# A change to a kernel

A Trainium2 kernel in Tile. Each change is traced through the code before it is run; then its result is given, and at the end why.

## The inputs

From the reference program:

~~~python
D_MODEL = 1024
BATCH = 1
SEQ = 512
DEPTH = 2
GRID_W = 64
CTX_LEN = 256
Q_BLOCK = 128
ROPE_THETA = 10000.0
EPS = 1e-6
N_MOD = 6
N_BRANCH = 3
CONV_DIM = 512
CONV_WIDTH = 31
MLA_HEADS = 8
MLA_Q_RANK = 384
MLA_KV_RANK = 256
MLA_NOPE = 64
MLA_ROPE = 32
MLA_V = 64
MLA_QK = MLA_NOPE + MLA_ROPE
GQA_HEADS = 8
GQA_KV_HEADS = 2
GQA_HEAD_DIM = 64
GQA_GROUP = GQA_HEADS // GQA_KV_HEADS
D_FF = 2816
FFN_CONV_WIDTH = 3
MLA_SCALE = MLA_QK ** -0.5
GQA_SCALE = GQA_HEAD_DIM ** -0.5
SECTION_WIDTHS = (2 * CONV_DIM, MLA_Q_RANK, MLA_KV_RANK, MLA_ROPE,
                  GQA_HEADS * GQA_HEAD_DIM, GQA_KV_HEADS * GQA_HEAD_DIM, GQA_KV_HEADS * GQA_HEAD_DIM,
                  N_BRANCH * D_MODEL)
IN_COLS = 2 * CONV_DIM + MLA_Q_RANK + MLA_KV_RANK + MLA_ROPE + (GQA_HEADS + 2 * GQA_KV_HEADS) * GQA_HEAD_DIM + N_BRANCH * D_MODEL
kernel_name = 'hybrid_conv_mla_gqa_dit_trunk'
~~~

The reference program's inputs, by name, type and shape:

~~~text
x: float32 [1, 512, 1024]
c: float32 [1, 1024]
ctx: float32 [1, 256, 1024]
c_ctx: float32 [1024]
w_mod: float32 [2, 1024, 6144]
b_mod: float32 [2, 6144]
g_norm1: float32 [2, 1024]
g_norm2: float32 [2, 1024]
w_in: float32 [2, 1024, 5536]
b_gate: float32 [2, 3072]
conv_dw_w: float32 [2, 31, 512]
conv_dw_b: float32 [2, 512]
conv_ln_g: float32 [2, 512]
conv_ln_b: float32 [2, 512]
w_conv_out: float32 [2, 512, 1024]
g_q_a: float32 [2, 384]
w_q_b: float32 [2, 384, 768]
g_kv_a: float32 [2, 256]
w_kv_b: float32 [2, 256, 1024]
g_mla_q: float32 [2, 96]
g_mla_k: float32 [2, 96]
w_mla_o: float32 [2, 512, 1024]
g_gqa_q: float32 [2, 64]
g_gqa_k: float32 [2, 64]
w_gqa_o: float32 [2, 512, 1024]
w_out: float32 [2, 1024, 1024]
w_up: float32 [2, 1024, 5632]
ffn_dw_w: float32 [2, 3, 5632]
ffn_dw_b: float32 [2, 5632]
w_down: float32 [2, 2816, 1024]
~~~

## The kernel

This version passes the check below. Parts that the changes do not touch are left out, as marked.

~~~python
from collections import deque
from contextlib import ExitStack
import concourse.bass as bass
import concourse.tile as tile
from concourse import mybir
from concourse._compat import with_exitstack
F32 = mybir.dt.float32
F32R = mybir.dt.float32r
I32 = mybir.dt.int32
AF = mybir.ActivationFunctionType
ALU = mybir.AluOpType
# ... lines 12 to 17 stand in the diff
QK, NOPE, ROPE = 96, 64, 32
DFF = 2816
KF = DFF // 128
GROUPS = [6, 6, 5, 5]
EPS = 1e-6
MLA_SCALE = QK ** -0.5
GQA_SCALE = NOPE ** -0.5
RAW_BUFS, SPLIT_BUFS, BIG_BUFS, HALF_BUFS = 4, 4, 42, 11
LAG = 4
PUMP = (1, 2, 4, 5)
POOL_LO = (2, 5)
DVE_HI, DVE_LO = (0,), (3,)
V_BMOD, V_GN1, V_GN2, V_BG = 0, 48, 56, 64
V_CW, V_CB, V_LG, V_LB = 88, 212, 216, 220
V_GQA, V_GKVA, V_FW, V_FB, V_N = 224, 227, 229, 361, 405
G_MQ, G_MK, G_GQ, G_GK = 0, 96, 192, 256
XS, CS = (0, NX, 0), (NX, NCTX, 1)
XA, XB = (0, NX // 2, 0), (NX // 2, NX // 2, 0)
class Step:
    def __init__(self, blocks, fn, budget):
        self.blocks, self.fn, self.budget = blocks, fn, budget
class Feeder:
    def __init__(self, blocks, load, split):
        self.blocks, self.load, self.split = blocks, load, split
# ... lines 42 to 78 left out
def trunk_kernel(ctx: ExitStack, tc: tile.TileContext, x_t, ctx_t, cc, vec, grow, ident, rope,
# ... lines 80 to 82 left out
    def nm(s):
        uid[0] += 1
        return f"{s}_{uid[0]}"
    const = ctx.enter_context(tc.tile_pool(name="const", bufs=1))
    rawp = ctx.enter_context(tc.tile_pool(name="rawp", bufs=RAW_BUFS))
    hip = ctx.enter_context(tc.tile_pool(name="hip", bufs=SPLIT_BUFS))
    lop = ctx.enter_context(tc.tile_pool(name="lop", bufs=SPLIT_BUFS))
    bigp = ctx.enter_context(tc.tile_pool(name="bigp", bufs=BIG_BUFS))
    pp = ctx.enter_context(tc.tile_pool(name="pp", bufs=HALF_BUFS))
    smp = ctx.enter_context(tc.tile_pool(name="smp", bufs=12))
    psp = ctx.enter_context(tc.tile_pool(name="psp", bufs=8, space=bass.MemoryType.PSUM))
# ... lines 94 to 100 stand in the diff
        return smp.tile([128, 48], F32, tag="sm", name=nm(s))
    def psum(s):
        return psp.tile([128, 512], F32, tag="ps", name=nm(s))
    def dram(s, shape, dt=F32):
        return drp.tile(shape, dt, name=nm(s))
    mm = nc.tensor.matmul
    dma = nc.sync.dma_start
    act = nc.scalar.activation
    V, P = nc.vector, nc.gpsimd
    def cpA(o, i, scale=1.0):
        act(out=o, in_=i, func=AF.Copy, scale=scale)
    def cpV(o, i):
        V.tensor_copy(out=o, in_=i)
    def tt(e, o, a, b, op):
        e.tensor_tensor(out=o, in0=a, in1=b, op=op)
    def stt(o, a, s, b, op0, op1):
        V.scalar_tensor_tensor(out=o, in0=a, scalar=s, in1=b, op0=op0, op1=op1)
    def f(ap):
        return ap.bitcast(F32)
    def warm(func):
# ... lines 121 to 133 stand in the diff
    x_d = [dram("xd", [128, T]) for _ in range(KD)]
    cv_d = [[[dram("cvd", [128, T]) for _ in range(2)] for _ in range(4)] for _ in range(L)]
    og_d = [[[dram("ogd", [128, T]) for _ in range(2)] for _ in range(4)] for _ in range(L)]
# ... lines 137 to 143 stand in the diff
    def WP(ap, n):
        return (ap, n, True, True)
    def R(ap, n):
        return (ap, n, False)
    def wload(blk):
        ap, n = blk[:2]
        r = rawp.tile([128, 1024], F32, tag="raw", name=nm("raw"))
        dma(r[:, 0:n], ap)
        return r
    def wsplit(blk, r):
        n = blk[1]
        hi = hip.tile([128, 1024], F32R, tag="hi", name=nm("hi"))
        lo = lop.tile([128, 1024], F32R, tag="lo", name=nm("lo"))
        cpA(hi[:, 0:n], r[:, 0:n])
# ... lines 158 to 175 stand in the diff
            (wh, wl), (ah, al) = wts[k], acts[k]
            for j, (w, a) in enumerate(((wh, ah), (wh, al), (wl, ah))):
                for p, (c0, cn, _) in pss:
                    mm(p[:, 0:cn], lhsT=w, rhs=a[:, c0:c0 + cn],
                       start=(k == 0 and j == 0), stop=(k == n - 1 and j == 2))
    def ktiles(b, k0, n, m=128):
        hi, lo = b
# ... lines 183 to 200 left out
        for _, p in rsqrt_parts(z, n):
# ... lines 202 to 212 left out
    def bcast(o, r, t0, nt, cp=None):
# ... lines 214 to 223 left out
        def add(self, srcs):
            fresh = [s for s in srcs if s[1] not in self.seen]
            rest = [s for s in srcs if s[1] in self.seen]
            for s, c0, n in fresh:
                act(out=self.acc[:, c0:c0 + n], in_=s, func=AF.Square)
                self.seen.add(c0)
            if rest:
                sq = big("sq")
                for s, c0, n in rest:
                    act(out=sq[:, c0:c0 + n], in_=s, func=AF.Square)
                    tt(V, self.acc[:, c0:c0 + n], self.acc[:, c0:c0 + n], sq[:, c0:c0 + n], ALU.add)
    class Norm:
# ... lines 236 to 240 left out
        def sums(self, ci):
            c0, n, _ = self.chunks[ci]
            self.r[ci] = rstd(colsum(self.ss.acc, c0 // 128, n // 128), n // 128, D)
        def spread(self, ci):
            c0, n, _ = self.chunks[ci]
# ... lines 246 to 248 left out
        def apply(self, ci, ks=range(KD), flush=None):
            l = self.l
            c0, n, s = self.chunks[ci]
# ... lines 252 to 303 left out
    def mod_tail(l, r, m):
# ... lines 305 to 311 left out
        if r in (0, 2):
# ... lines 313 to 315 left out
            stt(am[l][i][:], mods[l][:, o:o + 8, :], 1.0,
                vm[l][:, g:g + 8].unsqueeze(2).to_broadcast([128, 8, 2]), ALU.add, ALU.mult)
    def mod_step(l, r, kt):
        def fn(b):
            if kt == 0:
# ... lines 321 to 327 stand in the diff
                cpA(m[:], p[:])
                bgq.append(None)
                bgq.append((0.5, lambda: mod_tail(l, r, m)))
        add([R(w_mod[(l * 3 + r - 1) * 16 + kt * 2 + h], 1024) for h in range(2)], fn)
    m0 = {}
    def mod_load(j):
        m0[j] = [big("m0") for _ in range(3)]
        for i, t in enumerate(m0[j]):
            n = min(T, 2 * D - i * T)
            dma(t[:, 0:n], w_m0[j, :, i * T:i * T + n])
    def mod_mm(j):
# ... lines 339 to 345 stand in the diff
        return m
    def mod_fin(j, m):
        q, t = psum("modT"), small("modr")
        for c in range(2):
            nc.tensor.transpose(q[:, c * 128:(c + 1) * 128], m[:, c * 128:(c + 1) * 128], idn[:])
        tv, md = t[:, 0:4].rearrange("p (c s) -> p c s", c=2), mods[0][:, j:j + 9:8, :]
        V.tensor_reduce(out=tv, in_=q[:, 0:256].rearrange("p (c g x) -> p c x g", c=2, g=4)[:, :, 0:2, :],
                        axis=AX.X, op=ALU.add)
        tt(V, md, tv, vm[0][:, V_BMOD + j:V_BMOD + j + 9:8].unsqueeze(2).to_broadcast([128, 2, 2]), ALU.add)
        stt(am[0][0][:, j, :], mods[0][:, KD + j, :], 1.0,
# ... lines 356 to 358 left out
        for _ in range(n):
            if bg:
                mod_step(*bg.pop(0))
    st = {}
    def setup():
# ... lines 364 to 369 left out
        dma(cct[:], cc)
        mod_load(0)
        dma(idn[:], ident)
        dma(vm[0][:], vec[0, :, 0:V_BG])
        V.memset(ones[:], 1.0)
        dma(ones_d.rearrange("o (p w) -> (o p) w", w=128), ones[0:T // 128, :])
        V.memset(cs[:], 0.0)
        for m in mxs:
            P.memset(m[:], 0.0)
        st["n1"] = Norm(0, 0, st["X"], [XS, CS])
        n1 = st["n1"] = Norm(0, 0, st["X"], [XS, CS])
        for k in range(KD):
# ... lines 382 to 388 stand in the diff
        st["spread"] = lambda: bcast(n1.rb, n1.r[0], 0, T // 128, cpV)
    def layer(l):
        last = l == L - 1
        qseg = [XS] if last else [XS, CS]
        aseg = [XS, CS]
        n2seg = [XA, XB] if last else [XS, CS]
# ... lines 395 to 412 stand in the diff
            sg = big("sg")
            for p, s in pg:
                act(out=sg[:, s[0]:s[0] + s[1]], in_=p[:, 0:s[1]], func=AF.Sigmoid)
# ... lines 416 to 442 stand in the diff
            tiles = [[(psum("gl"), s) for s in qseg] for _ in range(4)]
            def done(i):
                (glu_a if i % 2 else glu_g)(i // 2, tiles[i])
# ... lines 446 to 449 left out
        def glu_first(b):
            n1, ws = st["n1"], [ktiles(x, 0, KD) for x in b]
            tiles = [[(psum("gl"), s) for s in qseg] for _ in range(4)]
            feeder.kept = list(range(feeder.n_take - 4, feeder.n_take))
# ... lines 454 to 460 stand in the diff
                def fn(_):
                    if j + 3 < KD:
                        mod_load(j + 3)
                    else:
                        feeder.limit = 1 << 30
                    m = mod_mm(j)
                    gemm(tiles[0], ws[0], n1.H, [j - 1])
                    mod_fin(j, m)
                    for ci in range(2):
                        n1.apply(ci, [j], ci == 1)
                    rest(j - 1)
# ... lines 472 to 498 left out
        for j in range(2, 4):
# ... lines 500 to 508 left out
            add([W(w_a[l, 2 * j + 1], 1024)], afn, bud)
        def latent(k, key, segs, gcol, blk):
            def fn(b):
                pz = [(psum("z"), s) for s in segs]
                gemm(pz, ktiles(b[0], 0, KD), st["H"])
                hi, lo = big("zh", F32R), big("zl", F32R)
                g = vcol(gcol + k)
                if k == 0:
                    st[key + "ss"] = SumSq()
                    st[key] = []
                for p, s in pz:
                    c = slice(s[0], s[0] + s[1])
                    act(out=hi[:, c], in_=p[:, 0:s[1]], func=AF.Copy, scale=g)
# ... lines 522 to 528 stand in the diff
        for i in range(2):
            latent(i, "kva", aseg, V_GKVA, 11 + i)
        def tok(wsrc, nb, kper, ncols, nt, evac, pre=None, tb=None):
            acc = {}
            for bi in range(nb):
                def fn(b, bi=bi):
                    H = st["H"]
                    hi, lo = b[0]
                    if bi == 0:
                        acc["p"] = [psum("tk") for _ in range(nt)]
                    if bi == 1 and pre:
                        pre()
                    kk = [k for k in range(bi * kper, min(KD, (bi + 1) * kper))]
                    for t in range(nt):
                        p, tc_ = acc["p"][t], slice(t * 128, (t + 1) * 128)
                        for i, k in enumerate(kk):
                            w = slice(i * ncols, (i + 1) * ncols)
                            hh, hl = H[k][0][:, tc_], H[k][1][:, tc_]
                            for q, (a, ww) in enumerate(((hh, hi[:, w]), (hh, lo[:, w]), (hl, hi[:, w]))):
                                mm(p[:, 0:ncols], lhsT=a, rhs=ww, start=(k == 0 and q == 0),
                                   stop=(k == KD - 1 and q == 2))
                        if bi == nb - 1:
                            evac(t, p)
                n = min(kper, KD - bi * kper) * ncols
                add([W(wsrc(bi, n), n)], fn, tb[bi] if tb else bud)
        def lat_rstd():
            st["rqa"] = rstd(colsum(st.pop("qass").acc, 0, nq), nq, 384)
            st["rkva"] = rstd(colsum(st.pop("kvass").acc, 0, 6), 6, 256)
        def kkv_evac(t, p):
            if t == 0:
                st["gt"] = [big("gt") for _ in range(6)]
            c = cpV if t == 5 else cpA
            c(kr[:, t, :], p[:, 0:32])
            c(st["gt"][t][:, 512:768], p[:, 32:288])
# ... lines 563 to 572 stand in the diff
            v5 = v.rearrange("p t (a b e) -> p t a b e", a=2, b=2)
            s5 = rp[:, :, ROPE:2 * ROPE].rearrange("p t (a b e) -> p t a b e", a=2, b=2)
            for a in range(2):
                for bb in range(2):
                    tt(P, tv[:, :, a, bb, :], v5[:, :, a, 1 - bb, :], s5[:, :, a, bb, :], ALU.mult)
            tt(P, v, v, rp[:, :, 0:ROPE], ALU.mult)
            tt(P, v, v, tmp[:, 0:4 * ROPE].rearrange("p (t e) -> p t e", t=4), ALU.add)
        def rope_tok(e, v, nh, dim, t, off):
            q4 = dim // 4
            rp = st["rp"][:, t * 192:(t + 1) * 192]
            c = rp[:, off:off + dim]
            s = rp[:, off + dim:off + 2 * dim]
            tmp = half("rt")
# ... lines 586 to 594 left out
        def head_ss(view, nh, hd, dst):
            sq = half("hs") if nh * hd <= 512 else big("hs")
            sv = sq[:, 0:nh * hd].rearrange("p (h e) -> p h e", h=nh)
            act(out=sv, in_=view, func=AF.Square)
            V.tensor_reduce(out=dst, in_=sv, axis=AX.X, op=ALU.add)
        def qproj(b):
            qa = st["qa"]
            Q = [big("qm") for _ in range(nq)]
            for t in range(nq):
                p = [psum("qp") for _ in range(2)]
                for k in range(3):
                    hh, hl = qa[k][0][:, t * 128:(t + 1) * 128], qa[k][1][:, t * 128:(t + 1) * 128]
                    hi, lo = b[k]
                    for q, (a, w) in enumerate(((hh, hi), (hh, lo), (hl, hi))):
                        for i in range(2):
                            mm(p[i][:, 0:384], lhsT=a, rhs=w[:, i * 384:(i + 1) * 384],
                               start=(k == 0 and q == 0), stop=(k == 2 and q == 2))
                for i in range(2):
                    (cpA if i else cpV)(Q[t][:, i * 384:(i + 1) * 384], p[i][:, 0:384])
# ... lines 614 to 620 stand in the diff
            def a(t):
# ... lines 622 to 628 stand in the diff
                cpV(r3[:, 0:n].rearrange("p (t h) -> p t h", h=8),
                    st["rqa"][:, 0:nq].unsqueeze(2).to_broadcast([128, nq, 8]))
                v = small("qv")
                tt(V, v[:, :n], ss[0][:, :n], r3[:, :n], ALU.mult)
                tt(V, v[:, :n], v[:, :n], r3[:, :n], ALU.mult)
                V.tensor_scalar(v[:, :n], v[:, :n], 1.0 / QK, EPS, op0=ALU.mult, op1=ALU.add)
                y[0] = rsqrt(v, n)
# ... lines 636 to 642 stand in the diff
                    if t < 4:
                        rope_tok(V, qv[:, :, NOPE:QK], 8, ROPE, t, 0)
                return fn
            bgq.extend((0.9, a(t)) for t in range(nq))
            bgq.append((3.4, b))
            bgq.extend((2.8, c(t)) for t in range(nq))
            g_post()
        def g_post():
            for (c0, nh, g0, ts_) in ((512, 2, G_GK, 6), (0, 8, G_GQ, nq)):
                n = ts_ * nh
                ss, y = [None], [None]
                def view(t, c0=c0, nh=nh):
                    return st["gt"][t][:, c0:c0 + nh * 64].rearrange("p (h e) -> p h e", h=nh)
                def a(t, nh=nh, ss=ss, view=view):
                    def fn():
                        if t == 0:
                            ss[0] = small("gss")
                        head_ss(view(t), nh, 64, ss[0][:, t * nh:(t + 1) * nh])
# ... lines 661 to 665 left out
                def c(t, nh=nh, g0=g0, y=y, view=view):
                    def fn():
                        qv = view(t)
                        for h in range(nh):
                            stt(qv[:, h, :], qv[:, h, :], y[0][:, t * nh + h:t * nh + h + 1], gg[:, g0:g0 + 64],
                                ALU.mult, ALU.mult)
                        if t < 4:
                            rope_tok(V, qv, nh, 64, t, 64)
# ... lines 674 to 677 left out
            def gv_split():
                vg = []
                for i in range(3):
                    a = big("vg", F32R)
                    for e in range(2):
# ... lines 683 to 686 left out
                        cpA(v3[:, :, 0:64], s3)
                        cpA(v3[:, :, 64:65], ones[:, 0:2].unsqueeze(2))
                        tt(V, a[:, o + 130:o + 258].rearrange("p (h e) -> p h e", e=64), s3, f(v3[:, :, 0:64]),
                           ALU.subtract)
# ... lines 691 to 693 left out
        def ln_start(_):
            acc = [st.pop(("cv", j)) for j in range(4)]
# ... lines 696 to 716 stand in the diff
            def e():
                z["rb"] = big("lrb")
                bcast(z["rb"], z["r"], 0, nq)
# ... lines 720 to 732 stand in the diff
                def fn():
                    for i, t in enumerate(z.pop(("o", j))):
                        dma(cv_d[l][j][i][:, :nT], f(t[:, :nT]))
                return fn
            bgq.append((2.6, a))
            bgq.extend((None, None))
            bgq.append((0.1, b))
            bgq.extend((2.1, c(j)) for j in range(4))
            bgq.extend((None, None))
            bgq.append((2.6, d))
            bgq.extend((None, None))
            bgq.append((0.1, e))
# ... lines 745 to 748 left out
            bgq.extend([None, (0, spill(2)), None, (0, spill(3))])
        def gate_spill():
            for d, o in st.get("gs", []):
                dma(d, o)
            st["gs"] = []
        def gate(i):
            br, m = i % 3, i // 3
            def fn(b):
                gate_spill()
                pz = [(psum("gt"), s) for s in qseg]
                gemm(pz, ktiles(b[0], 0, KD), st["H"])
                for p, s in pz:
# ... lines 761 to 767 stand in the diff
        for i in range(24):
            gate(i)
            if i < 22:
                bg_step()
        def attn_pre(_):
            st.pop("H"), st.pop("ln")
            gate_spill()
        add([], attn_pre)
        def kvproj(b):
# ... lines 777 to 781 left out
            K = [big("km") for _ in range(6)]
            VT = []
            for t in range(6):
                pk, pv = psum("pk"), psum("pv")
                for p, c0 in ((pk, 0), (pv, 512)):
                    for k in range(2):
                        hh, hl = kva[k][0][:, t * 128:(t + 1) * 128], kva[k][1][:, t * 128:(t + 1) * 128]
                        hi, lo = b[k]
# ... lines 790 to 796 stand in the diff
                v3 = va[:, 0:520].rearrange("p (h e) -> p h e", e=65)
                p3 = pv.rearrange("p (h e) -> p h e", e=64)
                act(out=v3[:, :, 0:64], in_=p3, func=AF.Copy, scale=r[:, t:t + 1])
                cpA(v3[:, :, 64:65], ones[:, 0:8].unsqueeze(2))
                stt(va[:, 520:712].rearrange("p (h e) -> p h e", e=64), p3[:, 0:3, :], r[:, t:t + 1],
                    f(v3[:, 0:3, 0:64]), ALU.mult, ALU.subtract)
                o = 320 * (t % 2)
                stt(vc_[:, o:o + 320].rearrange("p (h e) -> p h e", e=64), p3[:, 3:8, :], r[:, t:t + 1],
                    f(v3[:, 3:8, 0:64]), ALU.mult, ALU.subtract)
                VT.append((va, vc_, o))
                A.prologue(t + 1)
            st["K"], st["VT"] = K, VT
            k_post()
        add([W(w_kvb[l, k], 1024) for k in range(2)], kvproj)
        def k_post():
            K, r = st["K"], st["rkva"]
            z = {}
            def a(t):
# ... lines 815 to 821 stand in the diff
                sr, sq = small("krs"), half("krq")
                z["sr"] = sr
# ... lines 824 to 826 left out
                tt(P, kr[:], kr[:], gg[:, G_MK + NOPE:G_MK + QK].unsqueeze(1).to_broadcast([128, 6, ROPE]), ALU.mult)
                rope_kr()
                st.pop("rp")
            def b1():
                r3, s3, v = small("rkb"), small("skb"), small("kv")
# ... lines 832 to 834 left out
                tt(V, v[:], z["ss"][:], r3[:], ALU.mult)
                tt(V, v[:], v[:], r3[:], ALU.mult)
                tt(V, v[:], v[:], s3[:], ALU.add)
                V.tensor_scalar(v[:], v[:], 1.0 / QK, EPS, op0=ALU.mult, op1=ALU.add)
            def b2():
# ... lines 840 to 846 stand in the diff
                def rope():
                    tt(P, kv[:, :, NOPE:QK], kr[:, t, :].unsqueeze(1).to_broadcast([128, 8, ROPE]),
                       z["y"][:, yt].unsqueeze(2).to_broadcast([128, 8, ROPE]), ALU.mult)
                return [(0.4, nope), (0.4, rope)]
            bgq.extend((0.6, a(t)) for t in range(6))
            bgq.extend([(0.6, b), (0.8, b1)] + rsqrt_parts(z, 48) + [(0.2, b2)])
            for t in range(6):
                bgq.extend(c(t))
        def transp(dst, src, t0, n, rows):
            p = psum("tp")
            for i in range(n):
                nc.tensor.transpose(p[0:rows, i * 128:(i + 1) * 128], src(t0 + i), idn[:])
            dst(p, slice(t0 * 128, (t0 + n) * 128), n * 128)
        class Head:
# ... lines 861 to 873 left out
            def mcat(self, x):
                mx = mxs[0 if x else 1]
                n = 4 if x else 2
                mv = mx.rearrange("p (a b) -> p a b", b=32)[:, 0:n, 0]
# ... lines 878 to 880 left out
                else:
                    cpV(mv, m3[:, :, 0])
# ... lines 883 to 889 stand in the diff
        class GHead(Head):
            scale = GQA_SCALE
            def __init__(self, h):
                self.idx = self.h = h
                self.kv = h // 4
            def trans_a(self):
                h, kv = self.h, self.kv
                if h % 4 == 0:
                    kk, kl = big("kk", F32R), big("kl", F32R)
                    def ksrc(t):
                        return st["gt"][t][:, 512 + 64 * kv:576 + 64 * kv]
                    def kdst(p, c, n):
                        cpA(kk[0:64, c], p[0:64, 0:n])
                        tt(V, kl[0:64, c], p[0:64, 0:n], f(kk[0:64, c]), ALU.subtract)
# ... lines 904 to 910 stand in the diff
                h = self.h
                qs, q2 = big("qs", F32R), big("q2", F32R)
# ... lines 913 to 915 left out
                def dst(p, c, n):
                    cpA(qs[0:64, c], p[0:64, 0:n])
                    tt(V, qs[64:128, c], p[0:64, 0:n], f(qs[0:64, c]), ALU.subtract)
                transp(dst, src, 0, 4, 64)
                if not last:
                    transp(dst, src, 4, 2, 64)
                dma(f(q2[0:64, :nT]), f(qs[0:64, :nT]))
# ... lines 923 to 928 left out
            def v(self, t):
                a, o = st["vg"][t]
                kv = self.kv
                return a[:, o + 65 * kv:o + 65 * kv + 65], a[:, o + 130 + 64 * kv:o + 194 + 64 * kv]
        class MHead(Head):
            scale = MLA_SCALE
            def __init__(self, h):
                self.idx, self.h = h + 8, h
            def mk(self, srct, hi, lo, nt):
                def src(t):
                    return srct[t][:, self.h * QK:(self.h + 1) * QK]
                def dst(p, c, n):
                    cpA(hi[0:QK, c], p[0:QK, 0:n])
                    tt(V, lo[0:QK, c], p[0:QK, 0:n], f(hi[0:QK, c]), ALU.subtract)
                transp(dst, src, 0, 4, QK)
                if nt > 4:
# ... lines 945 to 951 stand in the diff
                self.mk(st["Q"], self.qh, self.ql, nq)
            def maxq(self, t):
                return self.qh[0:QK, t * 128:(t + 1) * 128], self.kh[0:QK, :]
            def mrow(self, c):
                return self.qh[96:97, c]
            def passes(self, kc, qc):
                return ((self.kh[0:QK, kc], self.ql[0:QK, qc]), (self.kl[0:QK, kc], self.qh[0:QK, qc]),
                        (self.kh[0:97, kc], self.qh[0:97, qc]))
# ... lines 960 to 964 left out
        class Attention:
# ... lines 966 to 1008 left out
            def pv(self, hd, u, pr):
                t, x = u
                _, hi, lo = pr
# ... lines 1012 to 1094 left out
            def run(self, _):
# ... lines 1096 to 1098 left out
                for g in range(len(seq) + LAG):
# ... lines 1100 to 1126 left out
                    if 2 <= h < 16:
                        if last and i == 0:
                            self.norm2(h - 2)
                        if i == (3 if last else 2) and not (last and h == 15):
                            self.norm3(h - 2)
                        if i == (4 if last else 3) and not (last and h == 15):
                            self.norm4(h - 2)
                    if last and h == 16 and i == 0:
                        self.norm3(13)
                    if last and h == 16 and i == 2:
                        self.norm4(13)
# ... lines 1138 to 1147 stand in the diff
                    if h == 13 and i == nu - 1:
                        st.pop("Q"), st.pop("K")
# ... lines 1150 to 1179 left out
        def merge_a(m):
            def fn(b):
                if m == 0:
                    st["mg"] = []
                if m + 1 < KD:
                    gates_a(m + 1)
                if m > 0:
                    gates_b(m)
                g = st.pop(("ga", m))
                tot = big("mt")
                for i, (br, acts) in enumerate(((0, st["cvo"]), (2, st["ogo"]))):
                    pss = [(psum("bx"), s) for s in qseg]
                    gemm(pss, ktiles(b[0], 4 * i, 4), acts)
                    if (m, i) == (0, 0):
                        st["A"].quick_a(15)
                    tmp = tot if i == 0 else big("mu")
                    for p, s in pss:
                        c = slice(s[0], s[0] + s[1])
                        tt(V, tmp[:, c], p[:, 0:s[1]], g[br, s[2]][:, 0:s[1]], ALU.mult)
                tt(P, tot[:, :nT], tmp[:, :nT], tot[:, :nT], ALU.add)
                st["tot", m] = tot
                if m == KD - 1:
                    st.pop("cvo"), st.pop("ogo")
            add([W(w_br[l, m, :, 0:1024], 1024)], fn)
        def merge_b(m):
            def fn(b):
                g = st.pop(("gb", m))
                tot, tmp = st.pop(("tot", m)), big("mu")
                pss = [(psum("bx"), s) for s in qseg]
                gemm(pss, ktiles(b[0], 0, 4), st["om"])
                hi, lo = big("mh", F32R), big("ml", F32R)
                for p, s in pss:
                    c = slice(s[0], s[0] + s[1])
                    tt(V, tmp[:, c], p[:, 0:s[1]], g[1, s[2]][:, 0:s[1]], ALU.mult)
                    tt(V, tot[:, c], tmp[:, c], tot[:, c], ALU.add)
                    cpA(hi[:, c], tot[:, c])
                    tt(V if m == 7 else P, lo[:, c], tot[:, c], f(hi[:, c]), ALU.subtract)
                st["mg"].append((hi, lo))
                if m >= KD - 2:
                    X = st.setdefault("X", [])
                    for k in range(4 * (m - KD + 2), 4 * (m - KD + 3)):
                        t = big("x")
                        if l == 0:
                            dma(t[:, 0:NX], x_t[k * 128:(k + 1) * 128, :])
                            dma(t[:, NX:T], ctx_t[k * 128:(k + 1) * 128, :])
                        else:
                            dma(t[:, :nT], x_d[k][:, :nT])
                        X.append(t)
                if m == 0:
                    warm(AF.Silu)
                if m == KD - 1:
                    st.pop("om")
                    st["nn"] = Norm(l, 1, st["X"], n2seg)
# ... lines 1233 to 1251 left out
                def fn(b):
                    acts = st[key][:nk]
                    pz = [[(psum("pz"), s) for s in qseg] for _ in range(2)]
                    ws = [ktiles(b[i], 0, nk) for i in range(2)]
                    for i in range(2):
                        gemm(pz[i], ws[i], acts, range(nk - 1))
                    for i in range(2):
                        gemm(pz[i], ws[i], acts, [nk - 1])
                        feeder.release()
                        update(m + i, pz[i], gcol)
                        if norm:
                            st[norm].square(m + i, [0, 1])
                        after(m + i)
                    if m + 2 == KD:
                        on_end()
                add([W(wsrc(m + i), nk * 128) for i in range(2)], fn)
            def quad(m):
                def fn(b):
                    acts = st[key][:nk]
                    ws = [ktiles(b[i], 0, nk) for i in range(4)]
                    N = st[norm]
                    for ci, s in enumerate(segs):
                        for i in range(4):
                            pz = [(psum("pz"), s)]
                            gemm(pz, ws[i], acts)
                            update(m + i, pz, gcol)
                            N.square(m + i, [ci])
                            if ci == 1:
                                after(m + i)
                                if i == 0:
                                    N.sums(0)
                                if i == 1:
                                    N.spread(0)
                                    N.apply(0, range(2))
                                if i == 2:
                                    N.apply(0, range(2, 4))
                                if i == 3:
                                    N.apply(0, range(4, KD))
                                feeder.release()
                    on_end()
# ... lines 1292 to 1303 left out
        def ffn_half(j, i, pz):
            acc = big("fc")
# ... lines 1306 to 1309 left out
            for p, s in pz:
                c0, n = s[0], s[1]
                stt(acc[:, c0 + 1:c0 + n], p[:, 0:n - 1], vcol(o), acc[:, c0 + 1:c0 + n], ALU.mult, ALU.add)
            for p, s in pz:
                c0, n = s[0], s[1]
                stt(acc[:, c0:c0 + n - 1], p[:, 1:n], vcol(o + 2), acc[:, c0:c0 + n - 1], ALU.mult, ALU.add)
            return acc
        def ffn_g(j, pz):
            acc = ffn_half(j, 1, pz)
            act(out=acc[:, :nT], in_=acc[:, :nT], func=AF.Silu)
            st["fg"] = acc
        def ffn_a(j, pz):
            acc, g = ffn_half(j, 0, pz), st.pop("fg")
# ... lines 1323 to 1327 left out
        def up(j):
            if j == 0:
                def fn(b):
                    n2 = st["nn"]
                    tiles, full = [], []
                    for i in range(4):
                        if last:
                            p = psum("up")
                            tiles.append([(p[:, s[0]:s[0] + s[1]], s) for s in n2seg])
                            full.append([(p, XS)])
                        else:
                            full.append([(psum("up"), s) for s in qseg])
                            tiles.append(full[-1])
                    def done(i):
                        (ffn_a if i % 2 else ffn_g)(i // 2, full[i])
                    first_quad(b, n2, tiles, done)
                    st["H2"] = n2.H
                    st.pop("nn")
                add([WP(w_up[l, i], 1024) for i in range(4)], fn)
            elif j > 1:
                def one(i):
                    def fn(b):
# ... lines 1350 to 1356 stand in the diff
        j0 = done = 0
        for gi, gn in enumerate(GROUPS):
            end = gi == len(GROUPS) - 1
            while done < min(KF, j0 + gn + 1):
                up(done)
                done += 1
            def after_d(m, end=end):
                x = st["X"][m]
# ... lines 1365 to 1371 stand in the diff
                def ending(_):
                    st.pop("H2")
                    if not last:
                        warm(AF.Sigmoid)
                        st["n1"] = Norm(1, 0, st["X"], aseg)
                add([], ending)
            project(lambda m, j0=j0, gn=gn: w_dn[l, m, :, j0 * 128:(j0 + gn) * 128], gn, "G", 40,
                    "n1" if end and not last else None, aseg, after_d, end_d)
            j0 += gn
    setup()
    bg += [(0, r, kt) for r in (1, 2) for kt in range(KD)]
    bg += [(1, r, kt) for r in range(3) for kt in range(KD)]
    for l in range(L):
        layer(l)
# ... lines 1386 to 1392 stand in the diff
def _prep(i):
    import numpy as np
    def kt(w, k, n):
        l = w.shape[0]
        return w.reshape(l, k, 128, n // 128, 128).transpose(0, 3, 2, 1, 4).reshape(l, n // 128, 128, k * 128)
    def pk(v, k):
        return v.reshape(L, k, 128).transpose(0, 2, 1)
    w_in = i["w_in"]
    o = np.cumsum([0, 2 * CD, 384, 256, ROPE, 512, 128, 128, 3 * D])
# ... lines 1402 to 1415 left out
    tok = np.arange(NX)
# ... lines 1417 to 1466 left out
~~~

## The check

Each version is built for the chip and then run in the instruction-level simulator with its race detector on. The run must end, and the outputs must be finite and agree with the reference within bounds. A version can fail by a data race, a semaphore race, a deadlock, NaN or inf, wrong values, a read of memory that it has not written, or a refusal by the build. The simulator fills memory that was never written with NaN and refuses most reads of bytes that still belong to an earlier tile. Tile gives a tile its slot at its first write; tiles of one tag take their slots in the order in which the code first writes them, while other ready work may be reordered; a deadlock over slots is found when the kernel is built.

## Change 1, to the kernel above

~~~diff
--- before.py
+++ after.py
@@ -12,6 +12,9 @@
 AX = mybir.AxisListType
 L, D, NX, NCTX = 2, 1024, 512, 256
 T = NX + NCTX
+CGAP = 15
+TC = T + CGAP
+TW = TC + 1
 KD = D // 128
 CW, CD = 31, 512
 NH = 8
@@ -94,7 +97,7 @@
     drp = ctx.enter_context(tc.tile_pool(name="drp", bufs=1, space=bass.MemoryType.DRAM))
     ctx.enter_context(tc.manual_schedule())
     def big(s, dt=F32):
-        return bigp.tile([128, T], dt, tag="big", name=nm(s))
+        return bigp.tile([128, TW], dt, tag="big", name=nm(s))
     def half(s, dt=F32):
         return pp.tile([128, 512], dt, tag="half", name=nm(s))
     def small(s):
@@ -121,13 +124,13 @@
         act(out=small("warm")[:, 0:1], in_=ones[:, 0:1], func=func)
     idn = const.tile([128, 128], F32, name="idn")
     ones = const.tile([128, 128], F32, name="ones")
-    cs = const.tile([128, KD, 32], F32, name="cs")
-    vct = const.tile([128, V_N], F32, name="vct")
+    cs = const.tile([128, 2 * KD + 30], F32, name="cs")
+    vct = const.tile([128, V_N - V_BG], F32, name="vct")
     vm = [const.tile([128, V_BG], F32, name=f"vm{l}") for l in range(L)]
     gg = const.tile([128, 320], F32, name="gg")
     mods = [const.tile([128, 48, 2], F32, name=f"mods{l}") for l in range(L)]
     am = [[const.tile([128, KD, 2], F32, name=f"am{l}{i}") for i in range(2)] for l in range(L)]
-    mxs = [const.tile([128, 128], F32, name=f"mxs{i}") for i in range(2)]
+    mxs = [const.tile([128, 128 - 64 * i], F32, name=f"mxs{i}") for i in range(2)]
     kr = const.tile([128, 6, ROPE], F32, name="kr")
     cct = const.tile([128, KD, 2], F32, name="cct")
     gate_d = [[[dram("gd", [128, T]) for _ in range(3)] for _ in range(KD)] for _ in range(L)]
@@ -137,7 +140,7 @@
     ones_d = dram("ones", [1, T])
     s_d = [[dram("sd", [2, T]) for _ in range(16)] for _ in range(L)]
     steps = []
-    def add(blocks, fn, budget=(0, 0)):
+    def add(blocks, fn, budget=0):
         steps.append(Step(blocks, fn, budget))
     def W(ap, n):
         return (ap, n, True)
@@ -158,18 +161,14 @@
         tt(P if len(blk) > 3 else V, lo[:, 0:n], r[:, 0:n], f(hi[:, 0:n]), ALU.subtract)
         return hi, lo
     feeder = Feeder([], wload, wsplit)
-    bgq, cvq = deque(), deque()
-    def pump(bv, bp):
+    bgq = deque()
+    def pump(bv):
         while bgq and bv > 0:
             x = bgq.popleft()
             if x is None:
                 break
             x[1]()
             bv -= x[0]
-        while cvq and bp > 0:
-            c, fn = cvq.popleft()
-            fn()
-            bp -= c
     def gemm(pss, wts, acts, kts=None):
         n = len(wts)
         for k in (range(n) if kts is None else kts):
@@ -321,7 +320,7 @@
                 mod_ps[0] = psum("mod")
             p = mod_ps[0]
             for j in range(4):
-                mm(p[32 * j:32 * j + 32, :], lhsT=cs[:, kt, :], rhs=b[j // 2][:, (j % 2) * 512:(j % 2 + 1) * 512],
+                mm(p[32 * j:32 * j + 32, :], lhsT=cs[:, 2 * kt:2 * kt + 32], rhs=b[j // 2][:, (j % 2) * 512:(j % 2 + 1) * 512],
                    start=(kt == 0), stop=(kt == KD - 1), tile_position=(0, 32 * j))
             if kt == KD - 1:
                 m = half("mrow")
@@ -339,7 +338,7 @@
         p, ts = psum("mod"), m0.pop(j)
         for kk in range(KD):
             g = kk % 4
-            mm(p[32 * g:32 * g + 32, 0:256], lhsT=cs[:, kk, :], rhs=ts[kk // 3][:, (kk % 3) * 256:(kk % 3 + 1) * 256],
+            mm(p[32 * g:32 * g + 32, 0:256], lhsT=cs[:, 2 * kk:2 * kk + 32], rhs=ts[kk // 3][:, (kk % 3) * 256:(kk % 3 + 1) * 256],
                start=(kk < 4), stop=(kk >= 4), tile_position=(0, 32 * g))
         m = half("mrow")
         cpA(m[:, 0:256], p[:, 0:256])
@@ -382,7 +381,7 @@
             n1.square(k, [0, 1])
         sg = small("sg")
         act(out=sg[:, 0:16], in_=cct[:].rearrange("p a b -> p (a b)"), func=AF.Sigmoid)
-        tt(V, cs[:, :, 0:2], cct[:], sg[:, 0:16].rearrange("p (a b) -> p a b", b=2), ALU.mult)
+        tt(V, cs[:, 0:2 * KD].rearrange("p (a b) -> p a b", b=2), cct[:], sg[:, 0:16].rearrange("p (a b) -> p a b", b=2), ALU.mult)
         n1.r[0] = n1.r[1] = rstd(colsum(n1.ss.acc, 0, T // 128), T // 128, D)
         mod_fin(0, mod_mm(0))
         n1.rb = big("rb")
@@ -395,18 +394,22 @@
         nq = 4 if last else 6
         nT = NX if last else T
         vv = vct
-        bud, tbud, gbud = ((3.0, 2.5), (1.0, 1.3), (4.0, 3.5)) if last else ((4.5, 5.0), (1.0, 1.9), (6.0, 6.0))
+        bud, gbud = (3.3, 4.4) if last else (5.0, 5.7)
+        nC = NX if last else TC
         def vcol(o):
-            return vv[:, o:o + 1]
+            return vv[:, o - V_BG:o - V_BG + 1]
+        def cseg(s):
+            c0 = s[0] + (CGAP if s[0] else 0)
+            return slice(c0, c0 + s[1])
         def gain_load(_):
-            dma(vct[:], vec[l])
+            dma(vct[:], vec[l, :, V_BG:V_N])
         if l > 0:
             add([], gain_load)
         def late_loads(_):
             dma(gg[:], grow[l:l + 1, :].to_broadcast([128, 320]))
             tt(V, gg[:, G_MQ:G_MQ + NOPE], gg[:, G_MQ:G_MQ + NOPE], gg[:, G_MK:G_MK + NOPE], ALU.mult)
             st["rp"] = big("rp")
-            dma(st["rp"][:], rope)
+            dma(st["rp"][:, :T], rope)
             if l == 0:
                 dma(vm[1][:], vec[1, :, 0:V_BG])
         def glu_g(j, pg):
@@ -416,27 +419,21 @@
             st["sg"] = sg
         def glu_a(j, pa):
             sg, y, acc = st.pop("sg"), big("y"), big("acc")
-            onpool = j in (1, 2)
             for p, s in pa:
                 c = slice(s[0], s[0] + s[1])
-                tt(V, y[:, c], p[:, 0:s[1]], sg[:, c], ALU.mult)
-                act(out=acc[:, c], in_=y[:, c], func=AF.Identity,
-                    scale=vcol(V_CW + j * CW + CW // 2), bias=vcol(V_CB + j))
+                tt(V, y[:, cseg(s)], p[:, 0:s[1]], sg[:, c], ALU.mult)
+            if not last:
+                P.memset(y[:, NX:NX + CGAP], 0.0)
+            act(out=acc[:, :nC], in_=y[:, :nC], func=AF.Identity,
+                scale=vcol(V_CW + j * CW + CW // 2), bias=vcol(V_CB + j))
             def tap(i):
                 def fn():
                     d = i - CW // 2
-                    w = vcol(V_CW + j * CW + i)
-                    tmp = big("ct") if onpool else None
-                    for s in qseg:
-                        a0, a1 = s[0] + max(0, -d), s[0] + s[1] - max(0, d)
-                        if tmp is None:
-                            stt(acc[:, a0:a1], y[:, a0 + d:a1 + d], w, acc[:, a0:a1], ALU.mult, ALU.add)
-                        else:
-                            cpA(tmp[:, a0:a1], y[:, a0 + d:a1 + d], w)
-                            tt(P, acc[:, a0:a1], acc[:, a0:a1], tmp[:, a0:a1], ALU.add)
+                    a0, a1 = max(0, -d), nC - max(0, d)
+                    stt(acc[:, a0:a1], y[:, a0 + d:a1 + d], vcol(V_CW + j * CW + i), acc[:, a0:a1],
+                        ALU.mult, ALU.add)
                 return fn
-            cost = nT / 768.0 * (1.9 if onpool else 1.06)
-            (cvq if onpool else bgq).extend((cost, tap(i)) for i in range(CW) if i != CW // 2)
+            bgq.extend((0.2 + nC / 940.0, tap(i)) for i in range(CW) if i != CW // 2)
             st["cv", j] = acc
         def glu0(b):
             n1 = st["n1"]
@@ -454,7 +451,7 @@
             st.pop("spread")()
             for j in range(1, 4):
                 mod_load(j)
-            dma(vct[:], vec[0])
+            dma(vct[:], vec[0, :, V_BG:V_N])
             for ci in range(2):
                 n1.apply(ci, [0], ci == 1)
             def step(j):
@@ -522,7 +519,7 @@
                     stt(lo[:, c], p[:, 0:s[1]], g, f(hi[:, c]), ALU.mult, ALU.subtract)
                 st[key + "ss"].add([(p[:, 0:s[1]], s[0], s[1]) for p, s in pz])
                 st[key].append((hi, lo))
-            add([W(w_a[l, blk], 1024)], fn, (bud[0] - 1.5, bud[1]))
+            add([W(w_a[l, blk], 1024)], fn, bud - 1.0)
         add([], late_loads)
         for i in range(3):
             latent(i, "qa", qseg, V_GQA, 8 + i)
@@ -563,10 +560,11 @@
         def gq_evac(t, p):
             (cpA if t % 2 else cpV)(st["gt"][t][:, 0:512], p[:])
         tok(lambda bi, n: w_kkv[l, :, bi * 864:bi * 864 + n], 3, 3, 288, 6, kkv_evac,
-            tb=(tbud, tbud, (0.0, 0.0)))
-        tok(lambda bi, n: w_gq[l, bi], 4, 2, 512, nq, gq_evac, lat_rstd, ((0.0, 0.0), tbud, tbud, tbud))
+            tb=(4.0, 4.0, 1.0))
+        tok(lambda bi, n: w_gq[l, bi], 4, 2, 512, nq, gq_evac, lat_rstd,
+            (2.5, 0.3, 2.5, 1.5) if last else (4.0, 0.5, 4.5, 2.5))
         def rope_kr():
-            rp = st["rp"].rearrange("p (t c) -> p t c", c=192)
+            rp = st["rp"][:, :T].rearrange("p (t c) -> p t c", c=192)
             q4, tmp = ROPE // 4, half("rt")
             tv = tmp[:, 0:4 * ROPE].rearrange("p (t a b e) -> p t a b e", t=4, a=2, b=2)
             v = kr[:, 0:4, :]
@@ -614,7 +612,7 @@
             st["Q"] = Q
             st.pop("qa")
             q_post()
-        add([W(w_qb[l, k], 768) for k in range(3)], qproj)
+        add([W(w_qb[l, k], 768) for k in range(3)], qproj, 4.0 if last else 6.0)
         def q_post():
             n = nq * 8
             ss, y = [None], [None]
@@ -622,7 +620,7 @@
                 def fn():
                     if t == 0:
                         ss[0] = small("qss")
-                    head_ss(st["Q"][t].rearrange("p (h e) -> p h e", h=8), 8, QK, ss[0][:, t * 8:t * 8 + 8])
+                    head_ss(st["Q"][t][:, :T].rearrange("p (h e) -> p h e", h=8), 8, QK, ss[0][:, t * 8:t * 8 + 8])
                 return fn
             def b():
                 r3 = small("rqb")
@@ -636,7 +634,7 @@
                 tt(V, y[0][:, :n], y[0][:, :n], r3[:, :n], ALU.mult)
             def c(t):
                 def fn():
-                    qv = st["Q"][t].rearrange("p (h e) -> p h e", h=8)
+                    qv = st["Q"][t][:, :T].rearrange("p (h e) -> p h e", h=8)
                     for h in range(8):
                         stt(qv[:, h, :], qv[:, h, :], y[0][:, t * 8 + h:t * 8 + h + 1], gg[:, G_MQ:G_MQ + QK],
                             ALU.mult, ALU.mult)
@@ -696,21 +694,20 @@
             z = {}
             def a():
                 t0, t1 = big("la"), big("lb")
-                tt(V, t0[:, :nT], acc[0][:, :nT], acc[3][:, :nT], ALU.add)
-                tt(V, t1[:, :nT], acc[1][:, :nT], acc[2][:, :nT], ALU.add)
-                tt(V, t0[:, :nT], t0[:, :nT], t1[:, :nT], ALU.add)
+                tt(V, t0[:, :nC], acc[0][:, :nC], acc[3][:, :nC], ALU.add)
+                tt(V, t1[:, :nC], acc[1][:, :nC], acc[2][:, :nC], ALU.add)
+                tt(V, t0[:, :nC], t0[:, :nC], t1[:, :nC], ALU.add)
                 z["s"] = t0
             def b():
                 z["pm"] = [(psum("mu"), s) for s in qseg]
                 for p, s in z["pm"]:
-                    mm(p[:, 0:s[1]], lhsT=ones[:], rhs=z["s"][:, s[0]:s[0] + s[1]], start=True, stop=True)
+                    mm(p[:, 0:s[1]], lhsT=ones[:], rhs=z["s"][:, cseg(s)], start=True, stop=True)
                 z["ss"] = SumSq()
             def c(j):
                 def fn():
                     for p, s in z["pm"]:
-                        cc_ = slice(s[0], s[0] + s[1])
-                        stt(acc[j][:, cc_], p[:, 0:s[1]], -1.0 / CD, acc[j][:, cc_], ALU.mult, ALU.add)
-                    z["ss"].add([(acc[j][:, s[0]:s[0] + s[1]], s[0], s[1]) for s in qseg])
+                        stt(acc[j][:, cseg(s)], p[:, 0:s[1]], -1.0 / CD, acc[j][:, cseg(s)], ALU.mult, ALU.add)
+                    z["ss"].add([(acc[j][:, cseg(s)], s[0], s[1]) for s in qseg])
                 return fn
             def d():
                 z["r"] = rstd(colsum(z["ss"].acc, 0, nq), nq, CD)
@@ -720,13 +717,16 @@
             def g(j):
                 def fn():
                     a_, sg = acc[j], [half("lsg") for _ in qseg]
+                    b_ = big("cb")
                     hi, lo = big("ch", F32R), big("cl", F32R)
-                    stt(a_[:, :nT], a_[:, :nT], vcol(V_LG + j), z["rb"][:, :nT], ALU.mult, ALU.mult)
-                    for (c0, n, i), t in zip(qseg, sg):
-                        act(out=t[:, 0:n], in_=a_[:, c0:c0 + n], func=AF.Sigmoid, bias=vcol(V_LB + j))
-                        stt(a_[:, c0:c0 + n], a_[:, c0:c0 + n], vcol(V_LB + j), t[:, 0:n], ALU.add, ALU.mult)
-                    cpA(hi[:, :nT], a_[:, :nT])
-                    tt(P, lo[:, :nT], a_[:, :nT], f(hi[:, :nT]), ALU.subtract)
+                    for s, t in zip(qseg, sg):
+                        c0, n, _ = s
+                        stt(b_[:, c0:c0 + n], a_[:, cseg(s)], vcol(V_LG + j), z["rb"][:, c0:c0 + n],
+                            ALU.mult, ALU.mult)
+                        act(out=t[:, 0:n], in_=b_[:, c0:c0 + n], func=AF.Sigmoid, bias=vcol(V_LB + j))
+                        stt(b_[:, c0:c0 + n], b_[:, c0:c0 + n], vcol(V_LB + j), t[:, 0:n], ALU.add, ALU.mult)
+                    cpA(hi[:, :nT], b_[:, :nT])
+                    tt(P, lo[:, :nT], b_[:, :nT], f(hi[:, :nT]), ALU.subtract)
                     z["o", j] = hi, lo
                 return fn
             def spill(j):
@@ -761,7 +761,7 @@
                     o = half("go")
                     act(out=o[:, 0:s[1]], in_=p[:, 0:s[1]], func=AF.Sigmoid, bias=vcol(V_BG + br * KD + m))
                     st["gs"].append((gate_d[l][m][br][:, s[0]:s[0] + s[1]], o[:, 0:s[1]]))
-                if not (bgq or cvq or st.get("ln")):
+                if not (bgq or st.get("ln")):
                     st["ln"] = True
                     ln_start(None)
             add([W(w_gate[l, br * KD + m], 1024)], fn, gbud)
@@ -790,7 +790,7 @@
                         for q, (a, w) in enumerate(((hh, hi), (hh, lo), (hl, hi))):
                             mm(p[:], lhsT=a, rhs=w[:, c0:c0 + 512], start=(k == 0 and q == 0),
                                stop=(k == 1 and q == 2))
-                cpA(K[t].rearrange("p (h e) -> p h e", h=8)[:, :, 0:NOPE], pk.rearrange("p (h e) -> p h e", h=8))
+                cpA(K[t][:, :T].rearrange("p (h e) -> p h e", h=8)[:, :, 0:NOPE], pk.rearrange("p (h e) -> p h e", h=8))
                 if t % 2 == 0:
                     vc_ = big("vc", F32R)
                 va = big("va", F32R)
@@ -815,7 +815,7 @@
                 def fn():
                     if t == 0:
                         z["ss"] = small("kss")
-                    head_ss(K[t].rearrange("p (h e) -> p h e", h=8)[:, :, 0:NOPE], 8, NOPE,
+                    head_ss(K[t][:, :T].rearrange("p (h e) -> p h e", h=8)[:, :, 0:NOPE], 8, NOPE,
                             z["ss"][:, t * 8:t * 8 + 8])
                 return fn
             def b():
@@ -840,7 +840,7 @@
                 z["yr"] = small("kyr")
                 tt(V, z["yr"][:], z["y"][:], z["r3"][:], ALU.mult)
             def c(t):
-                kv, yt = K[t].rearrange("p (h e) -> p h e", h=8), slice(t * 8, t * 8 + 8)
+                kv, yt = K[t][:, :T].rearrange("p (h e) -> p h e", h=8), slice(t * 8, t * 8 + 8)
                 def nope():
                     tt(V, kv[:, :, 0:NOPE], kv[:, :, 0:NOPE],
                        z["yr"][:, yt].unsqueeze(2).to_broadcast([128, 8, NOPE]), ALU.mult)
@@ -883,7 +883,7 @@
             def fin(self, x):
                 mx = mxs[0 if x else 1]
                 p = psum("mt")
-                nc.tensor.transpose(p[:, 0:128], mx[:], idn[:])
+                nc.tensor.transpose(p[0:128 if x else 64, 0:128], mx[:], idn[:])
                 for i in range(4 if x else 2):
                     c0 = (0 if x else 512) + i * 128
                     cpA(self.mrow(slice(c0, c0 + 128)), p[32 * i:32 * i + 1, 0:128], -1.0)
@@ -904,7 +904,7 @@
                         cpV(kk[64:128, c], f(kk[0:64, c]))
                     transp(kdst, ksrc, 0, 4, 64)
                     transp(kdst, ksrc, 4, 2, 64)
-                    dma(f(kl[64:65, :]), ones_d)
+                    dma(f(kl[64:65, :T]), ones_d)
                     st["gk"] = kk, kl
                 self.kk, self.kl = st["gk"]
             def trans_b(self):
@@ -945,7 +945,7 @@
                     transp(dst, src, 4, 2, QK)
             def trans_a(self):
                 self.kh, self.kl = big("kh", F32R), big("kl", F32R)
-                dma(f(self.kh[96:97, :]), ones_d)
+                dma(f(self.kh[96:97, :T]), ones_d)
                 self.mk(st["K"], self.kh, self.kl, 6)
             def trans_b(self):
                 self.qh, self.ql = big("qh", F32R), big("ql", F32R)
@@ -1138,10 +1138,10 @@
                     if not last and 1 <= h < 15 and i == nu - 1:
                         self.norm2(h - 1)
                     if h < 6 and i in PUMP:
-                        pump(0.3, 0)
+                        pump(0.3)
                     if h == 6 and i == 0:
                         while bgq:
-                            pump(1e9, 0)
+                            pump(1e9)
                     if h == 8 and i == LAG:
                         for k in ("gt", "vg", "gk"):
                             st.pop(k)
@@ -1350,7 +1350,7 @@
                         pz = [(psum("up"), s) for s in qseg]
                         gemm(pz, ktiles(b[0], 0, KD), st["H2"])
                         (ffn_a if i else ffn_g)(j, pz)
-                    add([W(w_up[l, 2 * j + i], 1024)], fn, (1, 0))
+                    add([W(w_up[l, 2 * j + i], 1024)], fn, 1)
                 one(0)
                 one(1)
                 bg_step()
@@ -1365,7 +1365,7 @@
                 if end and last:
                     dma(out[m * 128:(m + 1) * 128, :], x[:, :NX])
                 elif end:
-                    dma(x_d[m][:], x[:])
+                    dma(x_d[m][:], x[:, :T])
             def end_d(gn=gn, end=end):
                 del st["G"][:gn]
             if end:
@@ -1386,7 +1386,7 @@
     feeder.blocks = [b for s in steps for b in s.blocks]
     for s in steps:
         b = feeder.take(len(s.blocks))
-        pump(*s.budget)
+        pump(s.budget)
         s.fn(b)
         while feeder.n_done < feeder.n_take:
             feeder.release()
~~~

### Trace

1. Hunks in order.
- Constants: `CGAP=15`, `TC=783`, `TW=784`.
- `big` grows from [128,768] to [128,784], 42 buffers.
- `cs` becomes [128,46], `vct` [128,341], `mxs[1]` [128,64].
- `add` budget becomes a scalar. `pump` loses `cvq`.
- The modulation matmuls read `cs[:, 2*kt:2*kt+32]`. The write goes to `cs[:, 0:16]`.
- `vcol` subtracts `V_BG`; two `vct` loads take `V_BG:V_N`. `cseg` is added.
- `rp` is loaded as `[:, :T]`.
- `glu_a` uses a zero gap and one tap over both segments; all taps are on Vector.
- Budgets of `latent`, `tok`, `qproj`, gates and `up` change.
- `Q`, `K` and `rp` are cut to `:T` before rearranges.
- Layer norm uses `nC`/`cseg`; `g(j)` has a new tile `cb`.
- `fin` transposes 64 columns. `ones_d` and `x_d` copies are cut to `:T`.

2. Space, in bytes per partition.
- big: 42 × 3136 = 131712. Raw, hi and lo: 3 × 4 × 4096 = 49152. Half: 11 × 2048 = 22528. Small: 12 × 192 = 2304. Subtotal 205696.
- const: idn 512, ones 512, cs 184, vct 1364, vm 512, gg 1280, mods 768, am 256, mxs 768, kr 768, cct 64, together 6988.
- Total 212684. The Trainium skill's SBUF page gives about 208 KiB usable, about 212,800. A little over 100 bytes are left; rounding `cs` and `vct` up to 32 bytes costs 20 of them. It fits, narrowly.

3. `cs` with overlapping windows. At kt=0 the columns are 0..31, at kt=3 6..37, at kt=7 14..45, and the width is 46. `V.memset(cs[:], 0.0)` writes every byte before the product fills 0..15. Columns 2..15 of a window can now hold other kt values, so rows 2..15 of each PSUM group are finite but may no longer be zero. Does anything sum them? `mod_fin` takes `[:, :, 0:2, :]` from `x g`, so only rows 0 and 1 of each group count. The `mod_tail` reader is left out. The finite extra rows are harmless in every printed reader.

4. `vct`. `vec[l, :, V_BG:V_N]` is [128,341], matching the tile. The lowest `vcol` index is `V_BG + br*KD + m` = 64, column 0; the highest possible is 404, column 340. The indices below 64 (`V_BMOD`, `V_GN1`, `V_GN2`) are read from `vm`, which is still loaded with `0:V_BG`. This closes.

5. `mxs[1]`. `mcat` takes 64/32 = 2 groups and n=2. `fin` with x false writes `p[0:64, 0:128]` from a [128,64] input and the 128×128 identity, the same form as `transp` with 64 rows. It then reads rows 0 and 32 only. Gpsimd's `P.memset(m[:], 0.0)` covers all of it.

6. Convolution, layer 0. `y` holds 0..511, the gap 512..526, and the context 527..782. For d=+15 output 511 reads 526, which is zero. For d=-15 output 527 reads 512, which is zero. For d=+15 the range is 0..768 and reads 15..783 exclusive, so the last byte read is in column 782. Column 783 is never touched. The gap is written by `P.memset` before the `act` over `:nC`, so `acc` is fully written, its gap included. The bias and scale are added once, and the 30 other taps follow in queue order. In layer 1 `nC=512`, `qseg` is `[XS]`, no gap is needed, and the borders are clipped by `a0, a1`. The values agree with the two-segment form.

7. Layer norm. `a()` sums `:nC` over written bytes. `b()` reads `cseg(s)`: 0..511 and 527..782, widths 512 and 256, each within a bank. `SumSq` receives compact `s[0]`, so its `acc` is 768 wide as `colsum` expects. `g(j)` reads `acc[cseg]`, writes compact `b_`, and `hi`/`lo` take `:nT`. `cv_d` receives compact data.

8. Full-tile reads of the wider tile. `rp`, `Q`, `K`, `x` and the ones rows are cut to `:T`. `vg` and `va` use at most 712 columns. One uncut slice stays in the printed lines: `maxq` returns `self.kh[0:QK, :]`, now 784 wide. Does a consumer read columns 768..783? The consumer is left out. A matmul output is at most 512 columns, so the consumer must slice further; how it ends the second slice is not printed. The printed lines show no instruction that reads `kh` past 767.

9. Budgets. Every printed `add` now passes a number (`bud`, `bud - 1.0`, `tb[bi]`, `gbud`, `1`, `4.0`/`6.0`) or takes the default `0`. `pump(s.budget)` takes one. Both attention calls lose their second argument. No printed line uses `cvq`, `tbud` or `onpool` any more.

10. Slots in `big` before the gates, layer 0. A tap costs 0.2 + 783/940 = 1.033. Budget 5.0 runs 5 taps, 4.0 runs 4. With up to 20 taps in the j=2,3 steps, 20 in five latents and 4+4+1 in kkv, about 49 are done when `gt` is written, so one `y` is free and three live. Live: H 16 (taking the pairs as `big`), acc 4, y 3, qa 6, kva 4, two sums, rp 1, gt 6 = 42, exactly the pool. By `qproj` about 68 taps are done and two `y` live. The passing code at that point has also drained about 30 Pool taps and 40 Vector taps, leaving two `y`, and additionally needs a `ct` tile per Pool tap. The change does not raise this peak.

11. `qproj` again: without qa the count is 16+4+2+1+4+6+6 = 39. With qa it is 45, but qa is last read by PE matmuls that need no `big` slot and only 2 of 8 PSUM tiles per t, so they can run ahead of the waiting copies. The remaining `y` tiles are freed by taps that write no new tile. The removal of `ct` takes away the one tap that had to queue for a slot.

12. Gates and `ln_start`. After `qproj` 52 taps remain, about 6 per gate, so about 9 of 24 gates; `q_post` (25.6) takes about 4 more; `g_post`'s costs are partly left out. `attn_pre` does `st.pop("ln")`, so the queue must empty before gate 23. At an estimated gate 15 to 18 it does. The norm then starts later than before: with its `None` breaks, `b` falls three gates later and `c(3)` four, so the two `mu` PSUM tiles are returned within the gates or close to it. `d`, `e` and `g` may slip into attention.

13. Is slipping fatal? `g(j)` needs `cb`, `ch`, `cl` while acc tiles live on beside K, VT, Q and gt. H (16) is gone after `attn_pre`, which offsets K 6, va 6 and vc 3. The total with head tiles comes near 42, but head and gate allocations are partly left out, so no overflow can be shown. The queue is drained at h == 6, so values are not lost.

14. Weighing. The arithmetic, the indices, the operand shapes and the printed reads all close. The riskiest new access is the tap reading across the gap, closed by `P.memset(y[:, NX:NX + CGAP], 0.0)` before the `act` over `:nC`. The remaining risk is a slot deadlock from the later norm (step 13), then the uncut `kh` slice, then the narrow space total. None is demonstrated, so a pass is the forecast.

Verdict before the run: it passes the check (chance of passing: 64 in 100).

### Result

The version deadlocked.

~~~text
DeadlockException: Deadlock detected!
Tile cb_827_4629 (needed by I-4632, InstTensorScalarPtr from kernel.py::120) is waiting for a slot of tag 'big' of pool 'bigp' (bufs=42); all of that tag's slots are held by acc_268_803, acc_277_872, acc_287_997, acc_300_1128, gt_357_1636, gt_358_1637, gt_359_1638, gt_360_1639, gt_361_1640, gt_362_1641, kk_695_4171, kl_696_4172, km_706_4224, km_707_4225, km_708_4226, km_709_4227, km_710_4228, km_711_4229, lrb_822_4616, q2_729_4298, q2_798_4536, qm_394_1937, qm_395_1938, qm_396_1939, qm_397_1940, qm_398_1941, qm_399_1942, qs_728_4297, qs_797_4535, rp_304_1141, va_715_4246, va_718_4266, va_735_4 [cut]
Tile mx_848_4694 (needed by I-4695, InstMatmult from kernel.py::867) is waiting for a slot of tag 'ps' of pool 'psp' (bufs=8); all of that tag's slots are held by mod_613_3618, mx_834_4652, mx_835_4655, mx_847_4691, oc_845_4680, ox_792_4519, st_830_4640, st_841_4672.
If the tiles on a line above must be live at the same time, raise bufs= for their tag or give some of them another tag.
  line 1462, in kernel: with _tile.TileContext(nc) as tc:
~~~

## Trying a fix

Step 13 named it: `g(0)` slipped into attention. Its `cb_827` asks for a 43rd `big` slot while four `acc`, `lrb_822`, `gt`, `km`, `qm` and two heads' tiles hold them; the printed list is cut. The stalled Vector queue likely explains the `ps` line. Drain before `kvproj`, once `H` is free.

~~~diff
--- before.py
+++ after.py
@@ -773,4 +773,6 @@
             st.pop("H"), st.pop("ln")
             gate_spill()
+            while bgq:
+                pump(1e9)
         add([], attn_pre)
         def kvproj(b):
~~~

At the drain the gates no longer need the 16 `H` tiles, so about 25 `big` slots are held, with room for `cb`, `ch` and `cl`. Attention then starts without `acc` and `lrb`, leaving five slots more. PSUM holds two `mu` tiles and one `mod` tile at most beside short-lived ones. Risks are left-out head tiles, the uncut `kh` slice, and a layer 1 fault hidden so far. The slot count makes a pass likely. Chance of passing: 80 in 100.

The patched version passed the check.

The pass confirms that finishing the norm in `attn_pre` removes the slot shortage, and that neither the uncut `kh` slice nor a hidden layer 1 fault fails the check; the patched version was not run on a chip. The patch cures the fault and keeps the whole change. It gives up the overlap of the norm's remainder with attention, in both layers where any remains. Larger gate budgets might also serve, but they were not tried. The `ps` reading stays likely, not proven.

## Why change 1 failed

The rule comes from the check and the message: a tile's first write waits for a free slot of its tag, so the tiles live together must fit in `BIG_BUFS`. The instructions that would free slots lay behind the waiting write: `rp` is last used in `k_post`, queued behind the norm, and `qs`/`q2` need attention to advance. Before the change `g(j)` normalised in place, and half the taps went through `cvq`, so the norm likely ran earlier. The lateness weighs more than the extra tile: with all 42 slots held, `ch` and `cl` would have found no slot here even without `cb`.

On a chip. The build stops while the instructions are being ordered, so no program exists and nothing reaches a chip.

The trace in hindsight. Step 13 went wrong. It asked the right question, then closed it with "no overflow can be shown", setting H's 16 tiles against K, `va` and `vc` only. It named `acc`, Q and `gt` without counting them, and did not name `rp`, `vg` or `kk`/`kl`. The printed code keeps all of these alive: `acc` 4, `gt` 6, `rp` 1, Q 6, `vg` 3, `kk`/`kl` 2, K 6, `va` 6 and `vc` 3, together 37. `lrb` and one head's `qs`/`q2` make 40, and the second head's pair makes 42, so the pool is full before `cb`.

Step 12 left open whether the norm slips. Its own estimate of gate 15 to 18 makes it likely, since the `None` breaks put `e` about eight gates after `ln_start`. The message confirms it: `lrb_822` is numbered after the head tile `qs_797`, so `e`, and `g` after it, ran in attention.

Step 7 called `b_` compact without charging its slot. Step 14 then ranked the deadlock first among the remaining risks, yet forecast a pass. The patched version bears this out: with the norm finished before K and the heads take slots, the same `cb` fits.

To carry over. When a change adds a tile, or delays work that writes new tiles, count every tile of the tag still live at the latest point where it can be written, with the last uses queued behind it.
